# A change to a kernel

A Trainium2 kernel in Tile. Each change is traced through the code before it is run; then its result is given, and at the end why.

## The inputs

From the reference program:

~~~python
D_MODEL = 1024
BATCH = 1
SEQ = 512
DEPTH = 2
CHUNK = 64
QBLOCK = 128
HEAD_DIM = 64
EPS = 1e-6
H_FOX = 8
H_CHK = 8
N_LEFT_CHUNKS = 8
BAND = (N_LEFT_CHUNKS + 1) * CHUNK
REL_CLIP = 256
N_REL = CHUNK - 1 + REL_CLIP + 1
FORGET_BIAS = 3.0
H_SB = 8
H_MLA = 8
Q_LORA = 384
KV_LORA = 256
NOPE_DIM = 64
ROPE_DIM = 32
V_DIM = 64
ROPE_THETA = 10000.0
D_FF = 4 * D_MODEL
N_EVEN = (DEPTH + 1) // 2
N_ODD = DEPTH // 2
W_FOX = H_FOX * HEAD_DIM
W_CHK = H_CHK * HEAD_DIM
W_SB = H_SB * HEAD_DIM
W_MLA = H_MLA * V_DIM
SPLIT_AB = [W_FOX, W_FOX, W_FOX, H_FOX, W_CHK, W_CHK, W_CHK]
SPLIT_CD = [W_SB, W_SB, W_SB, Q_LORA, KV_LORA, ROPE_DIM]
IN_AB = sum(SPLIT_AB)
IN_CD = sum(SPLIT_CD)
MIX_AB = W_FOX + W_CHK
MIX_CD = W_SB + W_MLA
DEPTH_2 = 1
NORM_EPS = 1e-6
NEG_INF = -1e30
FORCE_SCORE = 1e9
DIFF_HEADS = 4
DIFF_VDIM = 2 * HEAD_DIM
DIFF_Q_BLOCK = 128
NSA_HEADS = 8
NSA_KV_GROUPS = 2
NSA_HPG = NSA_HEADS // NSA_KV_GROUPS
CMP_LEN = 32
CMP_STRIDE = 16
SEL_LEN = 64
WINDOW = 512
def setup_inputs(seed=0):
    out = dict(first_inputs(seed))
    for name, value in second_inputs(seed + 1).items():
        if name != "x":
            out[name + "_2"] = value
    return out
def setup_inputs(seed=0):
    import zlib
    import numpy as np
    out = dict(_drawn_inputs(seed))
    spreads = {}
    factors = {'rel_bias': 2.786,
     'q_norm': 8.0,
     'kv_norm': 5.384,
     'attn_norm_g_2': 4.949,
     'diff_subln_g_2': 7.46,
     'cmp_pe_k_2': 8.0,
     'cmp_pe_v_2': 3.51,
     'ffn_norm_g_2': 4.114,
     'final_norm_g_2': 2.808}
    for name, (base, spread) in spreads.items():
        noise = np.random.default_rng([zlib.crc32(name.encode()), seed]).standard_normal(out[name].shape)
        drawn = base * np.exp(spread * noise) if base else spread * noise
        out[name] = jnp.asarray(drawn.astype(out[name].dtype))
    for name, factor in factors.items():
        out[name] = (out[name] * factor).astype(out[name].dtype)
    return out
~~~

## The kernel

This version passes the check below. Parts that the changes do not touch are left out, as marked.

~~~python
import math
from contextlib import ExitStack, contextmanager
import numpy as np
import concourse.bacc as bacc
import concourse.bass as bass
import concourse.tile as tile
from concourse import mybir
from concourse.bass_utils import run_bass_kernel_spmd
F32 = mybir.dt.float32
F32R = mybir.dt.float32r
I32 = mybir.dt.int32
AF = mybir.ActivationFunctionType
ALU = mybir.AluOpType
AX = mybir.AxisListType
T = 512
D = 1024
NT = 4
KD = 8
BIG = 1e30
EPS = 1e-6
TWO_PI = 2 * math.pi
FF1 = 4096
# ... lines 23 to 28 stand in the diff
    def __init__(self):
        self.parts, self.index, self.off = [], {}, 0
    def _add(self, key, blocks, meta):
# ... lines 32 to 36 left out
        self.index[key] = (offs, meta)
    def stationary(self, key, w, cols=None):
        if cols is not None:
# ... lines 40 to 48 left out
    def moving(self, key, w, cols=None):
        if cols is not None:
# ... lines 51 to 60 left out
        self._add(key, [np.ascontiguousarray(b) for b in blocks], None)
# ... lines 62 to 74 left out
    pk = Packer()
# ... lines 76 to 189 left out
TABLE = {AF.Exp: "natural_log_exp_and_others", AF.Ln: "natural_log_exp_and_others", AF.Sin: "sin", AF.Silu: "silu"}
# ... lines 191 to 194 left out
        self.rec, self.eng = rec, eng
# ... lines 196 to 199 left out
class Recorder:
    ENG = ("tensor", "vector", "scalar", "gpsimd", "sync")
    def __init__(self, nc):
        self.nc, self.ops, self.hist, self.shift = nc, [], {}, 0
# ... lines 204 to 211 left out
    def later(self, k):
        old, self.shift = self.shift, k
        yield
        self.shift = old
# ... lines 216 to 228 left out
    def add(self, eng, name, args, kw):
        op = Op()
        op.eng, op.name, op.args, op.kw, op.n = eng, name, args, kw, len(self.ops)
# ... lines 232 to 239 left out
        op.acc = (reads, writes)
# ... lines 241 to 259 left out
        op.cost = self.cost(op)
        self.ops.append(op)
        return op
    def cost(self, op):
        n = max(size(a) for a in op.acc[1] + op.acc[0])
        out = op.args[0]
        psum = any(str(a.space).endswith(bass.MemoryType.PSUM) for a in op.acc[0])
        e = op.eng
        k = sum(isinstance(a, AP) for a in op.args[2:]) + sum(isinstance(a, AP) for a in op.kw.values())
        if op.name == "dma_start":
            return 450 if str(op.args[1].space).endswith(bass.MemoryType.DRAM) else 625
        if e == "tensor":
# ... lines 272 to 274 left out
            if op.args[2].dtype == F32:
                return max(4 * n / 2.4, 428)
            return n / 2.4 + 2.5
        if e == "scalar":
            return 93 + 0.833 * n - (40 if psum else 0) + 93 * k
        if e == "vector":
            if op.name == "reciprocal":
                return 67 + 6.3 * n
            if op.name in ("memset", "tensor_copy") or (op.name == "tensor_scalar" and not psum):
# ... lines 284 to 290 left out
            return 90 + 1.2 * n
        if op.name == "memset":
            return 36 + 0.83 * n
# ... lines 294 to 302 stand in the diff
        nc = self.nc
        if op.eng == "scalar" and op.name == "activation":
            t = TABLE.get(op.args[2])
            if t is not None and t != self.table:
                if t == TABLE[AF.Exp]:
                    nc.scalar.preload_act_table_set(t)
                self.table = t
        op.inst = getattr(getattr(nc, op.eng), op.name)(*op.args, **op.kw)
    def run(self, tc, reorder=True):
        ops = self.ops
        self.table = TABLE[AF.Exp]
        with tc.manual_schedule():
            self.nc.scalar.preload_act_table_set(self.table)
            for op in (self.schedule() if reorder else ops):
                self.issue(op)
    def sequence(self):
        first = math.inf
        for op in reversed(self.ops):
            op.prio = min([op.prio] + [self.ops[k].prio for k in op.succ])
            if op.group:
                op.prio = first = min(op.prio, first)
        return sorted(self.ops, key=lambda o: (o.prio, o.n))
    def schedule(self):
# ... lines 326 to 330 left out
        for op in ops:
            for d in op.deps:
                ops[d].succ.append(op.n)
            for t in op.tiles:
                users[t] = users.get(t, 0) + 1
        free = {tag: [0.0] * b for tag, b in self.bufs.items()}
        turn, at = {}, dict.fromkeys(self.bufs, 0)
        for rank, op in enumerate(self.sequence()):
# ... lines 339 to 343 left out
        at = dict.fromkeys(self.bufs, 0)
        held, done_at = set(), {}
        waiting = {tag: [] for tag in self.bufs}
        engs = self.ENG
# ... lines 348 to 354 stand in the diff
                heapq.heappush(pend[op.eng], (0.0, op.n))
        while len(order) < len(ops):
            best = None
            for e in engs:
                if avail[e]:
                    s = clock[e]
                elif pend[e]:
# ... lines 362 to 364 left out
                if best is None or s < best[0]:
                    best = (s, e)
            if best is None:
                raise RuntimeError("no instruction is ready: " + str({t: len(w) for t, w in waiting.items() if w}))
# ... lines 369 to 379 left out
            if short is not None:
                waiting[short].append(op.n)
                continue
            late = max([free[self.tag[t]][0] for t in need], default=0.0)
            if late > now:
                heapq.heappush(pend[e], (late, op.n))
# ... lines 386 to 394 left out
            cost = op.cost
            if e == "tensor":
                stat = self.region(op.args[1])
# ... lines 398 to 403 stand in the diff
            if op.name == "tensor_tensor_reduce":
                lat = dict.fromkeys(lat, 425)
            if op.name == "dma_start":
                nbytes = 4 * math.prod(n for _, n in op.args[0].ap)
                dma = max(dma, end + 650) + nbytes / 360
                end = dma
            op.end = end
            order.append(op)
            for k in op.succ:
                o = ops[k]
                o.ready = max(o.ready, end + lat.get(o.eng, 0))
# ... lines 415 to 417 left out
            for t in op.tiles:
                users[t] -= 1
                done_at[t] = max(done_at.get(t, 0.0), end + 200)
# ... lines 421 to 428 left out
class Net:
    def __init__(self, ctx, tc, pk, vec, cst, ins, out):
        self.tc = tc
        self.nc = self.rec = Recorder(tc.nc)
        self.pk, self.ins, self.out = pk, ins, out
        self.sb = ctx.enter_context(tc.tile_pool(name="sb", bufs=1))
        self.ps = ctx.enter_context(tc.tile_pool(name="ps", bufs=1, space=bass.MemoryType.PSUM))
        nc = self.nc
        self.n = 0
        vec, late = vec
# ... lines 439 to 457 left out
    def v(self, key, i=None):
        o, n = self.vec_at[key]
        return self.vt[:, o:o + n] if i is None else self.vt[:, o + i:o + i + 1]
    def c(self, key):
        o, n = self.cst_at[key]
        return self.ct[:, o:o + n]
# ... lines 464 to 466 left out
    def tl(self, tag, shape, dt=F32):
        self.n += 1
        bufs = self.BUFS.get(tag, 1)
        return self.rec.own(self.sb.tile(shape, dt, tag=tag, name=f"{tag}_{self.n}", bufs=bufs), tag, bufs)
    def psum(self, tag, shape=(128, 512)):
        self.n += 1
        bufs = self.PBUFS[tag]
        t = self.ps.tile(list(shape), F32, tag="ps" + tag, name=f"ps{tag}_{self.n}", bufs=bufs)
        return self.rec.own(t, "ps" + tag, bufs)
    def T(self):
        return self.tl("T", [128, 512])
    def pair(self, tag, w=512):
        return self.tl(tag, [128, 2, w], F32R)
    def small(self, n=4):
        return self.tl("sm" if n <= 16 else "sm32", [128, n])
# ... lines 482 to 485 left out
    def split(self, dst, src, scale=None):
        nc = self.nc
        hi, lo = dst[:, 0], dst[:, 1]
        if scale is None:
            nc.scalar.activation(hi, src, AF.Copy)
            nc.vector.tensor_tensor(lo, src, hi.bitcast(F32), ALU.subtract)
        else:
            nc.scalar.activation(hi, src, AF.Copy, scale=scale)
            nc.vector.scalar_tensor_tensor(lo, src, scale, hi.bitcast(F32), ALU.mult, ALU.subtract)
    def wblock(self, key, b):
        nc = self.nc
        off, w = self.pk.index[key][0][b]
        raw = self.tl("wr", [128, WB])[:, :w]
        hi = self.tl("wh", [128, WB], F32R)
        lo = self.tl("wl", [128, WB], F32R)
        nc.sync.dma_start(raw, self.ins["w"][off:off + 128 * w].rearrange("(p c) -> p c", p=128))
        nc.scalar.activation(hi[:, :w], raw, AF.Copy)
        nc.vector.tensor_tensor(lo[:, :w], raw, hi[:, :w].bitcast(F32), ALU.subtract)
        return hi, lo
    def gemm(self, key, mov, evac, ms=None):
        nc = self.nc
        kt, nm = self.pk.index[key][1]
        cur, blk = None, -1
        for m in range(nm):
            ps = self.psum("g")
            for k in range(kt):
                s = m * kt + k
                if s // 8 != blk:
                    blk = s // 8
                    cur = self.wblock(key, blk)
                c = slice(128 * (s % 8), 128 * (s % 8) + 128)
                hi, lo = cur[0][:, c], cur[1][:, c]
                nc.tensor.matmul(ps, hi, mov[k][:, 0], start=(k == 0), stop=False)
                nc.tensor.matmul(ps, hi, mov[k][:, 1], start=False, stop=False)
                nc.tensor.matmul(ps, lo, mov[k][:, 0], start=False, stop=(k == kt - 1))
            evac(m, ps)
    def gemm_tok(self, key, stat, evac, blk=None):
# ... lines 523 to 531 stand in the diff
                hi, lo = blk[k // nk][0][:, c], blk[k // nk][1][:, c]
                nc.tensor.matmul(ps[:, :n], stat[k][:, 0, ts], hi, start=(k == 0), stop=False)
                nc.tensor.matmul(ps[:, :n], stat[k][:, 0, ts], lo, start=False, stop=False)
                nc.tensor.matmul(ps[:, :n], stat[k][:, 1, ts], hi, start=False, stop=(k == kt - 1))
# ... lines 536 to 539 left out
    def move(self, dst, src):
        self.nc.sync.dma_start(dst.bitcast(F32), src.bitcast(F32))
    def square_add(self, acc, src, first, scale=None, tag="T"):
        nc = self.nc
        kw = {} if scale is None else {"scale": scale}
        if first:
            nc.scalar.activation(acc, src, AF.Square, **kw)
        else:
# ... lines 548 to 565 stand in the diff
    def rows(self, col, outs):
        nc = self.nc
        ps = self.psum("s")
        for i in range(NT):
            nc.tensor.transpose(ps[:, 128 * i:128 * i + 128], col[:, i:i + 1].to_broadcast([128, 128]), self.c("ident"))
        res = []
        for tag, f in outs:
            t = self.tl(tag, [128, 512])
            nc.scalar.activation(t, ps, AF.Copy, scale=f)
            res.append(t)
        return res
    def prep(self, m, gain, spill=False, sq=0):
        t = self.pair("h")
        self.split(t, self.x[m], scale=self.v(gain, m))
        self.h[m] = t
        if m == 0:
            self.acc = self.tl("acc", [128, 512])
        with self.rec.later(sq):
            self.square_add(self.acc, self.x[m], m == 0)
        if spill:
            self.spill(m)
# ... lines 587 to 593 stand in the diff
        self.nc.vector.tensor_tensor(x, ps, x, ALU.add)
    def scaled_pair(self, ps, rbc):
        t = self.tl("G", [128, 512])
        self.nc.vector.tensor_tensor(t, ps, rbc, ALU.mult)
        ab = self.pair("AB")
        self.split(ab, t)
        return ab
    def to_stack(self, ab):
        nc = self.nc
        q = self.tl("QS", [128, 2, 512], F32R)
        for u in range(2):
            r = slice(64 * u, 64 * u + 64)
# ... lines 606 to 608 left out
    def to_dup(self, ab):
        nc = self.nc
        res = []
        for u in range(2):
            k = self.pair("KK")
            r = slice(64 * u, 64 * u + 64)
            self.move(k[0:64], ab[r])
            self.move(k[64:128], ab[r])
            res.append(k)
        return res
    def scores(self, i, passes):
        nc = self.nc
        n = 128 * (i + 1)
        s = self.psum("s")
        for a, (st, mv) in enumerate(passes):
            nc.tensor.matmul(s[:, :n], st[:, 128 * i:128 * i + 128], mv[:, :n], start=(a == 0), stop=(a == len(passes) - 1))
        return s
    def softmax(self, i, passes, bias, gate=None):
# ... lines 627 to 630 left out
        m = self.small(4)
# ... lines 632 to 639 left out
    def turn(self, ps_list):
        nc = self.nc
        res = []
# ... lines 643 to 646 left out
                nc.tensor.transpose(pp[:, 128 * (i - j):128 * (i - j) + 128], ps_list[i][:, 128 * j:128 * j + 128], self.c("ident"))
# ... lines 648 to 662 left out
    def v_tiles(self, key, stat, rcol, extra=None, blk=None):
        nc = self.nc
        res = []
        def evac(i, ps):
            t = self.tl("V", [128, 4, 2, 64], F32R)
            src = ps[:, 0:256].rearrange("p (h d) -> p h d", h=4)
# ... lines 669 to 671 left out
            res.append(t)
            if extra is not None:
                extra(i, ps)
        self.gemm_tok(key, stat, evac, blk)
        return res
    def vhead(self, vt, u):
        return lambda j: vt[j][:, u].rearrange("p a d -> p (a d)")
    def qk(self, key, mov, rq, rk):
        res = [None, None]
        def evac(m, ps):
            ab = self.scaled_pair(ps, rq if m == 0 else rk)
            res[m] = ab
        self.gemm(key, mov, evac)
        return res
    def soft_head(self, passes, bias, v, dst, u, gate=None):
        ps_list = [self.softmax(i, passes, bias, gate) for i in range(NT)]
        pt = self.turn(ps_list)
        o = self.psum("o")
        self.av(o, pt, v)
        self.fold(o, dst, u)
    def finish_pair(self, t):
        o = self.pair("o")
        self.split(o, t)
        return o
    def out_proj(self, key, ops, last=None, before=None):
        def evac(m, ps):
            if before is not None:
                before(m)
            self.add_x(m, ps)
            if last is not None:
                self.prep(m, last)
            else:
                self.spill(m)
        if last is not None:
            self.start_norm()
        self.gemm(key, ops, evac)
    def out_part(self, key, ops):
        for m, ps in enumerate(self.gemm_iter(key, ops)):
# ... lines 710 to 717 stand in the diff
        return self.c("causal")[:, 384 - 128 * i:512]
    def even_mixer(self):
        nc = self.nc
        rbc, rbcq = self.finish_norm([("rbc", 1.0), ("rbcq", -0.125)])
        h = self.h
        z = self.small(32)
        def gates(i, ps):
            nc.vector.scalar_tensor_tensor(z[:, 8 * i:8 * i + 8], ps[:, 256:264], self.rcol[:, i:i + 1], self.v("bf"),
                                           ALU.mult, ALU.add)
        vt = self.v_tiles("fox_v0", h, self.rcol, gates, self.first)
        e = self.small(32)
        nc.scalar.activation(e, z, AF.Abs)
        nc.scalar.activation(e, e, AF.Exp, scale=-1.0)
        nc.scalar.activation(e, e, AF.Ln, bias=1.0)
        lf = self.small(32)
        nc.vector.scalar_tensor_tensor(lf, z, 0.0, e, ALU.min, ALU.subtract)
        ps = self.psum("s")
        tri = self.c2("tri", self.T()[:, 0:128])
        allones = self.T()[:, 0:128]
# ... lines 737 to 741 left out
        cum, ncum = self.small(32), self.small(32)
        nc.vector.tensor_scalar(cum, ps[:, 0:32], 1.0, None, ALU.mult)
        nc.vector.tensor_scalar(ncum, ps[:, 0:32], -1.0, None, ALU.mult)
        def fox_bias(hd):
            cps = self.psum("s")
            for i in range(NT):
                nc.tensor.transpose(cps[:, 128 * i:128 * i + 128], cum[:, 8 * i + hd:8 * i + hd + 1].to_broadcast([128, 128]),
                                    self.c("ident"))
            ck = self.T()
            nc.scalar.activation(ck, cps, AF.Copy)
            def bias(i):
# ... lines 753 to 755 left out
                nc.gpsimd.affine_select(b[:, n - 128:n], b[:, n - 128:n], pattern=[[-1, 128]], compare_op=ALU.is_ge,
                                        fill=BIG, base=0, channel_multiplier=1)
# ... lines 758 to 766 left out
        for kind, mk in (("fox", fox_bias), ("chk", chk_bias)):
            for t in range(4):
                if not (kind == "fox" and t == 0) and t % 2 == 0:
                    vt = self.v_tiles(f"{kind}_v{t // 2}", h, self.rcol)
                q, k = self.qk(f"{kind}_qk{t}", h, rbcq, rbc)
                qs = self.to_stack(q)
                kk = self.to_dup(k)
# ... lines 774 to 780 stand in the diff
                    self.soft_head(passes, mk(2 * t + u), self.vhead(vt, 2 * (t % 2) + u), ob, u)
                ops.append(self.finish_pair(ob))
        self.rec.flush()
        self.out_proj("out_ab1", ops[4:], "mlp0")
    def odd_mixer(self):
        nc = self.nc
        rbc, rbcq = self.finish_norm([("rbc", 1.0), ("rbcq", 0.125)])
        h = self.h
        ntri = self.tl("vcmp0", [128, 128], F32R)
        raw = self.c2("ntri", self.T()[:, 0:128])
        nc.scalar.activation(ntri, raw, AF.Copy)
# ... lines 792 to 794 left out
        for t in range(4):
            if t % 2 == 0:
                vt = self.v_tiles(f"sb_v{t // 2}", h, self.rcol)
            q, k = self.qk(f"sb_qk{t}", h, rbcq, rbc)
            ks = self.to_stack(k)
            qd = self.to_dup(q)
            ob = self.T()
# ... lines 802 to 805 left out
        def latent(key, n, mk, gain):
            acc = self.tl("acc", [128, 512])
            res = []
            def evac(m, ps):
                t = self.tl("G", [128, 512])
                nc.vector.tensor_tensor(t, ps, rbc, ALU.mult)
                o = mk()
                self.split(o, t, scale=self.v(gain, m))
# ... lines 814 to 820 stand in the diff
            nc.gpsimd.tensor_tensor(ck[0:32], C[0:32], rbc[0:32], ALU.mult)
            nc.gpsimd.tensor_scalar(sk[32:64], S[32:64], self.c("sgn")[32:64], 1.0, ALU.mult, ALU.mult)
            nc.gpsimd.tensor_tensor(sk[32:64], sk[32:64], rbc[32:64], ALU.mult)
# ... lines 824 to 826 left out
            self.split(krp[0:32], ck[0:32])
        self.gemm("kr", h, kr_evac)
        cq, rq = latent("cq", 384, lambda: self.pair("KK"), "qn")
        rqb, = self.rows(rq, [("rbcq", -(96.0 ** -0.5))])
        nc.gpsimd.tensor_tensor(C, C, rqb, ALU.mult)
        nc.gpsimd.tensor_tensor(S, S, rqb, ALU.mult)
        hold = {}
        def rope_evac(m, ps):
            hold[m] = ps
            if m == 1:
                hold["r"] = self.rope(hold[0], ps, C, S, "o")
        self.gemm("uq_rope", cq, rope_evac)
        r1, r2 = hold["r"]
        ckv, rkv = latent("ckv", 256, lambda: self.halves("V"), "kvn")
        rkb, = self.rows(rkv, [("rbc", 1.0)])
# ... lines 842 to 848 left out
        for t in range(4):
# ... lines 850 to 853 left out
            ob = self.T()
            for u in range(2):
                hd = 2 * t + u
                Q, K = self.pair("h"), self.pair("h")
                r = slice(64 * u, 64 * u + 64)
                self.move(Q[0:64], q[r])
                self.move(Q[64:80], r1[16 * hd:16 * hd + 16])
                self.move(Q[80:96], r2[16 * hd:16 * hd + 16])
                self.move(K[0:64], k[r])
                self.move(K[64:96], krp[0:32])
                passes = [(Q[0:96, 0], K[0:96, 0]), (Q[0:96, 0], K[0:96, 1]), (Q[0:96, 1], K[0:96, 0])]
# ... lines 865 to 871 stand in the diff
    def stick_head(self, ks, qd, v, dst, u, ntri, nones):
        nc = self.nc
        sp, at = [None] * NT, [None] * NT
# ... lines 875 to 877 left out
        for j in range(NT - 1, -1, -1):
            w = 512 - 128 * j
            z = self.psum("s")
# ... lines 881 to 884 left out
            nc.scalar.activation(e, e, AF.Exp, scale=-1.0)
            nc.scalar.activation(e, e, AF.Ln, bias=1.0)
            nc.vector.scalar_tensor_tensor(e, z[:, :w], 0.0, e, ALU.max, ALU.add)
            nc.gpsimd.affine_select(e[:, 0:128], e[:, 0:128], pattern=[[1, 128]], compare_op=ALU.is_gt, fill=0.0, base=0,
                                    channel_multiplier=-1)
            if j == 0:
                sp[0] = self.pair("pt0")
            s = sp[j]
            nc.gpsimd.tensor_scalar(s[:, 0], e, 1.0, 1.0, ALU.mult, ALU.mult)
            nc.vector.tensor_tensor(s[:, 1], e, s[:, 0].bitcast(F32), ALU.subtract)
            y = self.psum("p")
# ... lines 896 to 901 left out
            e = self.tl("P", [128, 512])[:, :w]
            nc.scalar.activation(e, y[:, :w], AF.Exp)
            nc.gpsimd.affine_select(e[:, 0:128], e[:, 0:128], pattern=[[1, 128]], compare_op=ALU.is_gt, fill=0.0, base=0,
# ... lines 905 to 907 left out
            nc.vector.tensor_tensor(a_[:, 1], e, a_[:, 0].bitcast(F32), ALU.subtract)
# ... lines 909 to 912 left out
    def sincos(self, pos, freq, tag="strip"):
# ... lines 914 to 926 left out
        nc.vector.tensor_tensor(nl, n, r, ALU.subtract)
# ... lines 928 to 940 left out
        nc.scalar.activation(C, nl, AF.Sin, scale=-1.0, bias=self.c("halfpi"))
# ... lines 942 to 945 left out
    def rope(self, pa, pb, c, s, tag):
        nc = self.nc
        res = []
        for x, y, op in ((pa, pb, ALU.subtract), (pb, pa, ALU.add)):
# ... lines 950 to 953 left out
            if tag is None:
                res.append(a)
                continue
            o = self.pair(tag)
            self.split(o, a)
            res.append(o)
        return res
    def mlp(self, layer, nxt, aside=None):
        nc = self.nc
        rbc, = self.finish_norm([("rbc", 1.0)])
        h = self.h
# ... lines 965 to 971 stand in the diff
                nc.vector.scalar_tensor_tensor(t, ps, 0.0, rbc, ALU.max, ALU.mult)
                nc.scalar.activation(t, t, AF.Square)
                hid.append(self.hidden(m, t))
# ... lines 975 to 982 left out
    def hidden(self, m, t):
        if m < 4:
            o = self.pair("KK")
            self.split(o, t)
            return o
        o = self.halves("V")
        self.split(o, t)
# ... lines 990 to 992 left out
    def prep2(self, m):
        nc = self.nc
        if m == 0:
            self.gg = self.tl("gg", [128, 8])
            nc.vector.tensor_tensor(self.gg, self.v("final1"), self.v("mix2"), ALU.mult)
            self.acc = self.tl("acc", [128, 512])
            self.acc2 = self.tl("P", [128, 512])
        t = self.pair("h")
        self.split(t, self.x[m], scale=self.gg[:, m:m + 1])
        self.h[m] = t
        self.square_add(self.acc, self.x[m], m == 0)
        self.square_add(self.acc2, self.x[m], m == 0, scale=self.v("final1", m))
        self.spill(m)
# ... lines 1006 to 1016 stand in the diff
        self.rcol = rcol
        rbc, rbcq = self.rows(rcol, [("rbc", 1.0), ("rbcq", -0.125)])
        C, S = self.cs
        ck = self.tl("X4", [128, 2, 512])
        cq = self.tl("X4", [128, 2, 512])
        for a, b in ((ck, rbc), (cq, rbcq)):
            nc.gpsimd.tensor_tensor(a[:, 0], C, b, ALU.mult)
            nc.gpsimd.tensor_tensor(a[:, 1], S, b, ALU.mult)
        rx, = self.rows(r1, [("strip", 1.0)])
        L = self.tl("P", [128, 256])
        nc.sync.dma_start(L, self.ins["late"][:, 0:256])
        la = self.small(64)
# ... lines 1029 to 1032 left out
        nc.scalar.activation(lam[:, 0:2], lam[:, 0:2], AF.Exp)
        lam_init = 0.8 - 0.6 * math.exp(-0.3 * 0)
        nc.vector.tensor_tensor(lam[:, 2:3], lam[:, 1:2], lam[:, 0:1], ALU.subtract)
# ... lines 1036 to 1038 left out
        def diff_operands(g, qtag, ktag):
            return (self.roped_stacks(f"dq{g}", h, cq, qtag), self.roped_dups(f"dk{g}", h, ck, ktag),
                    self.wide_v(f"dv{g}", h, rcol))
        def diff_heads(qs, kk, vd):
            for w in range(2):
                ps_list = []
                for i in range(NT):
                    n = 128 * (i + 1)
                    p0 = self.softmax(i, [(qs[w][:, 0], kk[2 * w][:, a]) for a in range(2)], self.causal)
                    p1, r = self.softmax(i, [(qs[w][:, 1], kk[2 * w + 1][:, a]) for a in range(2)], self.causal, "raw")
                    lr = self.small(4)
# ... lines 1050 to 1053 left out
                o = self.psum("o")
# ... lines 1055 to 1065 left out
        hold, kwin, ksel, raw = {}, [], [], {}
# ... lines 1067 to 1092 left out
        with self.rec.later(LATER):
# ... lines 1094 to 1114 left out
            hv = self.compress("v", raw["v"])
            next(hv)
            vt = self.v_tiles("nsa_v", h, rcol, gates)
            hv = next(hv)
            hk = self.compress("k", raw["k"])
# ... lines 1120 to 1124 left out
            late = self.tl("P", [128, 256])
# ... lines 1126 to 1128 left out
        def gate(b, act):
            def evac(m, pz):
                z, e = act(m), self.tl("G", [128, 512])
                nc.vector.tensor_tensor(z, pz, rbc, ALU.mult)
                nc.scalar.activation(e, z, AF.Abs)
                nc.scalar.activation(e, e, AF.Exp, scale=-1.0)
                nc.scalar.activation(e, e, AF.Ln, bias=1.0)
                nc.vector.scalar_tensor_tensor(z, z, 0.0, e, ALU.min, ALU.subtract)
                nc.scalar.activation(z, z, AF.Exp)
            return evac
        part = []
        def part_tile(m):
            if m < 4:
                return self.tl("V", [128, 512])
            if m % 2 == 0:
                hold["part"] = self.tl("AB", [128, 2, 512])
            return hold["part"][:, m % 2]
        ops = []
        def nsa_heads(g, qs):
            vcmp, kcmp = hold["cmp"]
            pc = None
            for v in range(2):
                ob = self.T()
                for w in range(2):
                    u = 2 * v + w
                    hd = 4 * g + u
                    o = self.psum("o")
                    for br, kk in ((1, ksel[g]), (2, kwin[g])):
                        q = qs[v][:, w]
# ... lines 1158 to 1161 left out
                    if pc is None:
                        pc = self.cmp_probs(g, qs, kcmp, gt)
                    for a in range(2):
                        nc.tensor.matmul(o, vcmp[g][32 * u:32 * u + 32], pc[32 * u:32 * u + 32, a], start=False, stop=(a == 1))
                    self.fold(o, ob, w)
# ... lines 1167 to 1181 stand in the diff
            if m % 2 == 0:
                hold["sg"] = self.tl("X4", [128, 2, 512])
            sg.append(hold["sg"][:, m % 2])
            return sg[m]
        with self.rec.later(LATER):
# ... lines 1187 to 1189 left out
        def merge(m, py):
            t = self.T()
            nc.vector.tensor_tensor(t, py, sg[m], ALU.mult)
            nc.gpsimd.tensor_tensor(t, t, part[m], ALU.add)
            o = self.pair("KK" if m < 4 else "QS" if m < 6 else "AB")
            self.split(o, t)
            mer.append(o)
        self.rec.flush()
# ... lines 1198 to 1202 left out
    def gemm_iter(self, key, mov):
        nc = self.nc
        kt, nm = self.pk.index[key][1]
        cur, blk = None, -1
        for m in range(nm):
            ps = self.psum("g")
            for k in range(kt):
                s = m * kt + k
                if s // 8 != blk:
                    blk = s // 8
                    cur = self.wblock(key, blk)
                c = slice(128 * (s % 8), 128 * (s % 8) + 128)
# ... lines 1215 to 1218 left out
            yield ps
    def subln(self, o, factor):
        nc = self.nc
# ... lines 1222 to 1228 stand in the diff
        return self.finish_pair(y)
    def roped(self, key, h, cs):
        ps = []
# ... lines 1232 to 1234 left out
    def roped_stacks(self, key, h, cs, tag):
        nc = self.nc
        a, b = self.roped(key, h, cs)
        res = []
        for v in range(2):
            q = self.pair(tag)
            for w in range(2):
                r = slice(32 * (2 * v + w), 32 * (2 * v + w) + 32)
# ... lines 1243 to 1245 left out
            res.append(q)
        return res
    def roped_dups(self, key, h, cs, tag):
        nc = self.nc
        a, b = self.roped(key, h, cs)
        res = []
        for u in range(4):
            k = self.pair(tag)
            r = slice(32 * u, 32 * u + 32)
# ... lines 1255 to 1257 left out
            res.append(k)
        return res
    def wide_v(self, key, stat, rcol):
        nc = self.nc
        res = []
        def evac(i, ps):
            t = self.tl("V", [128, 2, 2, 128], F32R)
            src = ps[:, 0:256].rearrange("p (h d) -> p h d", h=2)
# ... lines 1266 to 1271 left out
    def compress(self, n, src):
# ... lines 1273 to 1281 left out
        ps = self.psum("g")
# ... lines 1283 to 1290 left out
        act = self.tl("P", [128, 512])
        e, y = act[0:62, 0:256], act[0:62, 256:512]
        nc.scalar.activation(e, ps[0:62, 0:256], AF.Exp, scale=-1.0)
        nc.scalar.activation(y, ps[0:62, 0:256], AF.Copy)
# ... lines 1295 to 1297 left out
        ps = self.psum("g")
        for m in range(2):
            nc.tensor.transpose(ps[:, 64 * m:64 * m + 62], y[:, 128 * m:128 * m + 128], self.c("ident")[0:62, 0:62])
        hid = self.tl("P", [128, 2, 2, 32])
# ... lines 1302 to 1305 left out
    def cmp_tiles(self, hk, hv, late):
        nc = self.nc
        w2 = {}
        for n in "kv":
            a, b = self.late_at[f"w2{n}"]
            w2[n] = late[:, a - 256:a - 256 + b].rearrange("p (m d) -> p m d", m=2)
        vcmp = []
        for g in range(2):
            rep = self.tl("strip", [128, 2, 4, 32])
            for u in range(4):
                nc.vector.tensor_copy(rep[:, :, u], hv[:, :, g])
            ps = self.psum("g")
            for m in range(2):
                nc.tensor.matmul(ps[:, 0:64], rep[:, m].rearrange("p u c -> p (u c)"), w2["v"][:, m], start=(m == 0), stop=(m == 1))
            t = self.tl(f"vcmp{g}", [128, 128], F32R)
            nc.scalar.activation(t[:, 0:64], ps[:, 0:64], AF.Copy)
            nc.vector.tensor_tensor(t[:, 64:128], ps[:, 0:64], t[:, 0:64].bitcast(F32), ALU.subtract)
            vcmp.append(t)
# ... lines 1324 to 1344 stand in the diff
        for i in range(NT):
            nc.vector.tensor_tensor(p4[:, i], s4[:, i], cm[:, i:i + 1].to_broadcast([128, 4, 32]), ALU.add)
        p3 = p.rearrange("p (a c) -> p a c", c=32)
        m, sm = self.small(16), self.small(16)
        nc.vector.tensor_reduce(m, p3, axis=AX.X, op=ALU.min)
        nc.vector.tensor_tensor(p3, p3, m.unsqueeze(2).to_broadcast([128, 16, 32]), ALU.subtract)
        nc.scalar.activation(p, p, AF.Exp, scale=-1.0)
        nc.vector.tensor_reduce(sm, p3, axis=AX.X, op=ALU.add)
        r = self.small(16)
# ... lines 1354 to 1358 left out
        pp = self.psum("p")
        for i in range(NT):
            nc.tensor.transpose(pp[:, 128 * i:128 * i + 128], p[:, 128 * i:128 * i + 128], self.c("ident"))
        t = self.halves("P")
        self.split(t, pp)
        return t
    def swiglu(self, nxt):
        nc = self.nc
        rbc, = self.finish_norm([("rbc", 1.0)])
        h = self.h
        for s in range(3):
# ... lines 1370 to 1372 left out
            for m, pg in enumerate(gw):
                t = self.T()
                nc.vector.tensor_tensor(t, pg, rbc, ALU.mult)
                nc.scalar.activation(t, t, AF.Silu)
                nc.gpsimd.tensor_tensor(t, t, rbc, ALU.mult)
                pu = next(uw)
# ... lines 1379 to 1385 left out
    def load(self, sq):
        nc = self.nc
        nc.sync.dma_start(self.vt, self.ins["vec"])
        self.start_norm()
        self.first = []
        for m in range(KD):
            self.fetch(m)
            if m % 4 == 0:
# ... lines 1394 to 1402 stand in the diff
            self.acc = self.tl("acc", [128, 512])
        if m < KD - 1:
            self.square_add(self.acc, self.x[m], m == 0)
            nc.scalar.activation(self.x[m], self.x[m], AF.Copy, scale=self.v("final2", m))
    def finish(self):
        nc = self.nc
        last = KD - 1
        sq = self.T()
# ... lines 1411 to 1417 stand in the diff
            nc.sync.dma_start(self.out[128 * m:128 * m + 128], self.x[m])
    def dump(self):
        for m in range(KD):
            self.fetch(m)
# ... lines 1422 to 1428 stand in the diff
        self.mlp(0, lambda m: self.prep(m, "mix1", True), lambda: self.tables("p1", "freq1"))
        self.odd_mixer()
        self.mlp(1, self.prep2, lambda: self.tables("p2", "freq2"))
# ... lines 1432 to 1434 left out
    def run_part(self, s):
        if s == "m0":
            self.even_mixer()
        elif s == "f0":
            self.refresh("mlp0")
            self.mlp(0, lambda m: None)
        elif s == "m1":
# ... lines 1442 to 1444 left out
        elif s == "m2":
# ... lines 1446 to 1451 left out
        elif s == "f2":
# ... lines 1453 to 1455 left out
    def refresh(self, gain):
        self.start_norm()
        for m in range(KD):
            self.fetch(m)
            self.prep(m, gain, gain in ("mix0", "mix1"))
# ... lines 1461 to 1468 left out
    pk, (vec, late), cst = pack_weights(i), pack_vectors(i), constants()
# ... lines 1470 to 1484 left out
def build(pk, vec, cst, arrays, stages=None, reorder=True, **tck):
# ... lines 1486 to 1493 left out
    nc.rec = net.rec
    return nc
def kernel(**inputs):
    pk, vec, cst, arrays = arrange(inputs)
# ... lines 1498 to 1500 left out
~~~

## The check

Each version is built for the chip and then run in the instruction-level simulator with its race detector on. The run must end, and the outputs must be finite and agree with the reference within bounds. A version can fail by a data race, a semaphore race, a deadlock, NaN or inf, wrong values, a read of memory that it has not written, or a refusal by the build. The simulator fills memory that was never written with NaN and refuses most reads of bytes that still belong to an earlier tile. Tile gives a tile its slot at its first write; tiles of one tag take their slots in the order in which the code first writes them, while other ready work may be reordered; a deadlock over slots is found when the kernel is built. The race detector takes semaphore waits and drains, with what follows from them, as order. Queue order serves between TensorE's matmuls and transposes, except in the row-tile case below; on another engine it does not order a compute instruction's write after an earlier compute instruction's read, whatever the distance. It also counts as data races, when nothing orders them, two engines on one PSUM bank and 32-partition quadrant, reads included; two matmuls from different row tiles of one tiling mode into one bank and quadrant; and two Pool instructions in which different Q7 cores both read or both write the same 16 partitions, the cores being counted from each operand's start partition. A wait on an engine's compute instruction covers its earlier compute instructions. Most reads of SBUF or PSUM bytes last written under another tensor's name are refused, padding included.

## Change 1, to the kernel above

~~~diff
--- before.py
+++ after.py
@@ -23,6 +23,8 @@
 FF2 = 2816
 WB = 1120
 LATER = 2000
+FILL0 = 300
+FILL1 = 150
 OUT0 = (0, 2, 3, 3)
 OUT1 = (2, 2, 2, 2)
 class Packer:
@@ -294,9 +296,9 @@
         return 958 if n <= 4 else 60 + 2.3 * n
     LAT = {
         "tensor": dict(vector=197, scalar=197, gpsimd=197, sync=200),
-        "vector": dict(tensor=245, scalar=130, gpsimd=155, sync=150),
-        "scalar": dict(tensor=275, vector=142, gpsimd=170, sync=170),
-        "gpsimd": dict(tensor=135, vector=70, scalar=75, sync=100),
+        "vector": dict(tensor=245, scalar=130, gpsimd=155, sync=150, vector=127),
+        "scalar": dict(tensor=275, vector=142, gpsimd=170, sync=170, scalar=143),
+        "gpsimd": dict(tensor=135, vector=70, scalar=75, sync=100, gpsimd=110),
         "sync": dict(tensor=950, vector=910, scalar=910, gpsimd=910, sync=910),
     }
     def issue(self, op):
@@ -348,7 +350,7 @@
         clock = dict.fromkeys(engs, 0.0)
         pend = {e: [] for e in engs}
         avail = {e: [] for e in engs}
-        dma, last = 0.0, None
+        dma, last, table = 0.0, None, TABLE[AF.Exp]
         order = []
         for op in ops:
             if not op.left:
@@ -398,6 +400,9 @@
                 if stat != last:
                     cost = max(cost, 107)
                 last = stat
+            elif op.name == "activation" and TABLE.get(op.args[2], table) != table:
+                table = TABLE[op.args[2]]
+                cost += 1280
             end = now + cost
             clock[e] = end
             lat = self.LAT[e]
@@ -523,9 +528,9 @@
         nc = self.nc
         kt, n = self.pk.index[key][1]
         nk = WB // n
-        blk = blk or [self.wblock(key, b) for b in range(len(self.pk.index[key][0]))]
+        first, blk = blk is not None, blk or [self.wblock(key, b) for b in range(len(self.pk.index[key][0]))]
         for i in range(NT):
-            ps = self.psum("g")
+            ps = self.psum("p" if first and i == 3 else "g")
             ts = slice(128 * i, 128 * i + 128)
             for k in range(kt):
                 c = slice(n * (k % nk), n * (k % nk) + n)
@@ -548,18 +553,19 @@
             t = self.tl(tag, [128, 512])
             nc.scalar.activation(t, src, AF.Square, **kw)
             nc.gpsimd.tensor_tensor(acc, acc, t, ALU.add)
-    def mean_cols(self, acc, n):
+    def mean_cols(self, acc, n, eps=None):
         nc = self.nc
         ps = self.psum("s")
         for i in range(NT):
             nc.tensor.matmul(ps[:, i:i + 1], acc[:, 128 * i:128 * i + 128], self.c("ones"), start=True, stop=True)
         ms = self.small()
-        nc.vector.tensor_scalar(ms, ps[:, 0:4], 1.0 / n, None, ALU.mult)
+        if eps is None:
+            nc.vector.tensor_scalar(ms, ps[:, 0:4], 1.0 / n, None, ALU.mult)
+        else:
+            nc.vector.tensor_scalar(ms, ps[:, 0:4], 1.0 / n, eps, ALU.mult, ALU.add)
         return ms
-    def rsqrt(self, ms):
-        nc = self.nc
-        t = self.small()
-        nc.vector.tensor_scalar(t, ms, EPS, None, ALU.add)
+    def rsqrt(self, t):
+        nc = self.nc
         r = self.small()
         nc.gpsimd.tensor_tensor(r, t, self.c("mhalf"), ALU.pow)
         return r
@@ -587,7 +593,7 @@
     def start_norm(self):
         self.h = [None] * KD
     def finish_norm(self, outs):
-        self.rcol = self.rsqrt(self.mean_cols(self.acc, D))
+        self.rcol = self.rsqrt(self.mean_cols(self.acc, D, EPS))
         return self.rows(self.rcol, outs)
     def add_x(self, m, ps, tag="x"):
         x = self.fetch(m, tag)
@@ -710,8 +716,8 @@
             self.add_x(m, ps, "P")
             self.spill(m)
             yield
-    def fill(self, work, n):
-        with self.rec.later(LATER):
+    def fill(self, work, n, shift):
+        with self.rec.later(shift):
             for _ in range(n):
                 next(work, None)
     def causal(self, i):
@@ -774,7 +780,7 @@
                 if kind == "chk":
                     if t == 0:
                         half = self.out_part("out_ab0", ops[:4])
-                    self.fill(half, OUT0[t])
+                    self.fill(half, OUT0[t], FILL0)
                 ob = self.T()
                 for u in range(2):
                     passes = [(qs[:, u], kk[u][:, 0]), (qs[:, u], kk[u][:, 1])]
@@ -814,7 +820,7 @@
                 self.square_add(acc, t, m == 0, tag="G")
                 res.append(o)
             self.gemm(key, h, evac)
-            return res, self.rsqrt(self.mean_cols(acc, n))
+            return res, self.rsqrt(self.mean_cols(acc, n, EPS))
         krp = self.pair("KK")
         def kr_evac(m, ps):
             ck, sk = self.tl("G", [128, 512]), self.tl("G", [128, 512])
@@ -865,7 +871,7 @@
                 self.soft_head(passes, lambda i: chm[:, 384 - 128 * i:512], self.vhead(vt, 2 * (t % 2) + u), ob, u)
             if t == 0:
                 half = self.out_part("out_cd0", ops[:4])
-            self.fill(half, OUT1[t])
+            self.fill(half, OUT1[t], FILL1)
             ops.append(self.finish_pair(ob))
         self.rec.flush()
         self.out_proj("out_cd1", ops[4:], "mlp1")
@@ -965,7 +971,7 @@
         for s in range(4):
             hid = []
             if s == 3 and aside is not None:
-                with self.rec.later(3000):
+                with self.rec.later(100):
                     aside()
             def up_evac(m, ps):
                 t = self.T()
@@ -1006,11 +1012,12 @@
     def hybrid_mixer(self):
         nc = self.nc
         h = self.h
-        r1 = self.rsqrt(self.mean_cols(self.acc, D))
+        r1 = self.rsqrt(self.mean_cols(self.acc, D, EPS))
         m2 = self.mean_cols(self.acc2, D)
         t = self.small()
         nc.vector.tensor_tensor(t, m2, r1, ALU.mult)
         nc.vector.tensor_tensor(t, t, r1, ALU.mult)
+        nc.vector.tensor_scalar(t, t, EPS, None, ALU.add)
         r2 = self.rsqrt(t)
         rcol = self.tl("rcol", [128, 4])
         nc.vector.tensor_tensor(rcol, r1, r2, ALU.mult)
@@ -1167,15 +1174,14 @@
                 ops.append(self.finish_pair(ob))
         with self.rec.later(LATER):
             qs1 = self.roped_stacks("nq1", h, cq, "X4")
+            hk = next(hk)
             yw, zw = self.gemm_iter("ya", aops), self.gemm_iter("mg0", h)
             for m in range(KD):
                 part.append(part_tile(m))
                 gate(0, lambda m: part[m])(m, next(zw))
+                if m == 0:
+                    hold["cmp"] = self.cmp_tiles(hk, hv, late)
                 nc.vector.tensor_tensor(part[m], next(yw), part[m], ALU.mult)
-                if m == 0:
-                    hk = next(hk)
-                if m == 1:
-                    hold["cmp"] = self.cmp_tiles(hk, hv, late)
         nsa_heads(0, qs0)
         sg = []
         def sg_tile(m):
@@ -1222,7 +1228,7 @@
         y, s = self.T(), self.T()
         nc.scalar.activation(y, o, AF.Copy)
         nc.scalar.activation(s, o, AF.Square)
-        ms = self.mean_cols(s, 128)
+        ms = self.mean_cols(s, 128, EPS)
         r = self.rsqrt(ms)
         rb, = self.rows(r, [("T", factor)])
         nc.vector.scalar_tensor_tensor(y, y, self.v("subln", 0), rb, ALU.mult, ALU.mult)
@@ -1324,21 +1330,27 @@
         ps = self.psum("g")
         for m in range(2):
             nc.tensor.matmul(ps[0:64, 0:64], w2["k"][:, m], hk[:, m].rearrange("p g c -> p (g c)"), start=(m == 0), stop=(m == 1))
-        kcmp = self.tl("kcmp", [128, 2, 64], F32R)
-        for d in (0, 64):
-            nc.scalar.activation(kcmp[d:d + 64, 0], ps[0:64, 0:64], AF.Copy)
-        for d in (0, 64):
-            nc.vector.tensor_tensor(kcmp[d:d + 64, 1], ps[0:64, 0:64], kcmp[0:64, 0].bitcast(F32), ALU.subtract)
+        kcmp = [self.tl(tag, [128, 2, 224], F32R) for tag in ("acc", "rbcq")]
+        for g, k in enumerate(kcmp):
+            nc.vector.memset(k, 0.0)
+            src, c = ps[0:64, 32 * g:32 * g + 32], slice(96, 128)
+            for d in (0, 64):
+                nc.scalar.activation(k[d:d + 64, 0, c], src, AF.Copy)
+            for d in (0, 64):
+                nc.vector.tensor_tensor(k[d:d + 64, 1, c], src, k[0:64, 0, c].bitcast(F32), ALU.subtract)
         return vcmp, kcmp
     def cmp_probs(self, g, qs, kcmp, gt):
         nc = self.nc
         s = self.psum("s")
+        for u in range(4):
+            for a in range(2):
+                nc.tensor.matmul(s, kcmp[g][:, a, 96 - 32 * u:224 - 32 * u], qs[u // 2][:, u % 2],
+                                 start=(u == 0 and a == 0), stop=(u == 3 and a == 1))
+        p = self.tl("P", [128, 512])
+        nc.scalar.activation(p, s, AF.Copy)
+        s = self.psum("s")
         for i in range(NT):
-            for u in range(4):
-                for a in range(2):
-                    nc.tensor.matmul(s[:, 128 * i + 32 * u:128 * i + 32 * u + 32], qs[u // 2][:, u % 2, 128 * i:128 * i + 128],
-                                     kcmp[:, a, 32 * g:32 * g + 32], start=(a == 0), stop=(a == 1))
-        p = self.tl("P", [128, 512])
+            nc.tensor.transpose(s[:, 128 * i:128 * i + 128], p[:, 128 * i:128 * i + 128], self.c("ident"))
         p4 = p.rearrange("p (i u c) -> p i u c", i=4, u=4)
         s4 = s.rearrange("p (i u c) -> p i u c", i=4, u=4)
         cm = self.cmask.rearrange("p (i c) -> p i c", i=4)
@@ -1394,9 +1406,19 @@
                 self.first.append(self.wblock("fox_v0", m // 4))
             if m == 1:
                 nc.sync.dma_start(self.ct, self.ins["cst"])
+        acc = [self.tl("acc", [128, 512]), self.tl("P", [128, 512])]
         for m in range(KD):
-            self.prep(m, "mix0", sq=sq)
+            t = self.h[m] = self.pair("h")
+            self.split(t, self.x[m], scale=self.v("mix0", m))
+            with self.rec.later(sq):
+                a = acc[m % 2]
+                t = a if m < 2 else self.T()
+                nc.scalar.activation(t, self.x[m], AF.Square)
+                if m >= 2:
+                    (nc.vector if m % 2 else nc.gpsimd).tensor_tensor(a, a, t, ALU.add)
             self.x[m] = None
+        nc.vector.tensor_tensor(acc[0], acc[0], acc[1], ALU.add)
+        self.acc = acc[0]
     def last_sq(self, m):
         nc = self.nc
         if m == 0:
@@ -1411,7 +1433,7 @@
         nc.scalar.activation(sq, self.x[last], AF.Square)
         nc.vector.tensor_tensor(self.acc, self.acc, sq, ALU.add)
         nc.scalar.activation(self.x[last], self.x[last], AF.Copy, scale=self.v("final2", last))
-        r, = self.rows(self.rsqrt(self.mean_cols(self.acc, D)), [("rbc", 1.0)])
+        r, = self.rows(self.rsqrt(self.mean_cols(self.acc, D, EPS)), [("rbc", 1.0)])
         for m in range(KD):
             e = nc.gpsimd if m % 3 == 2 else nc.vector
             e.tensor_tensor(self.x[m], self.x[m], r, ALU.mult)
@@ -1422,7 +1444,7 @@
             self.nc.sync.dma_start(self.out[128 * m:128 * m + 128], self.x[m])
     def run(self, stages=None):
         st = lambda s: stages is None or s in stages
-        self.load(60 if stages is None else 0)
+        self.load(120 if stages is None else 0)
         if stages is not None:
             return self.run_part(stages)
         self.even_mixer()
~~~

### Trace

1. The hunks, in order.
 - Constants FILL0 and FILL1.
 - `LAT` gains same-engine entries for vector, scalar and gpsimd.
 - `schedule` gains a `table` variable and a 1280 cost.
 - `gemm_tok` takes its fourth PSUM tile from tag "p" when a block list is passed.
 - `mean_cols` takes `eps`, and `rsqrt` loses its add.
 - `finish_norm`, `latent`, `subln`, `finish` and `r1` pass EPS, while `m2` does not and `t` gains an explicit add.
 - `fill` takes a shift (300 or 150 for 2000), and `aside` moves from 3000 to 100.
 - `hk = next(hk)` and `cmp_tiles` move earlier.
 - `kcmp` becomes two [128, 2, 224] F32R tiles in tags "acc" and "rbcq".
 - `cmp_probs` computes transposed scores, copies them and transposes them back.
 - `load` keeps two square accumulators, "acc" and "P".
 - `run` passes 120.

2. LAT. The readers are `o.ready = max(o.ready, end + lat.get(o.eng, 0))` and the `dict.fromkeys(lat, 425)` variant. Both accept a new key. The estimated ready time moves, and with it the order that `schedule` returns can move; semaphores are Tile's. This closes.

3. The table cost. `elif op.name == "activation" and TABLE.get(op.args[2], table) != table` hangs off `if e == "tensor"`. Activations pass their function third, for example `activation(hi, src, AF.Copy)`. Copy is absent from TABLE, so the default equals `table` and nothing is added. `issue` keeps its own `self.table`, so the loads actually emitted depend on final order as before. This closes.

4. `first, blk = blk is not None, blk or [...]`. The right side is a tuple evaluated before assignment, so `first` sees the old `blk`. With `self.first` it is True, and for i = 0, 1, 2 the tag is "g", for i = 3 it is "p". `stick_head` already calls `self.psum("p")`, so the PBUFS key exists. The default shape is (128, 512), and `gates` reads columns 256 to 264, inside it. One extra "p" tile is used before any attention "p" tile and is released after its evac, so it holds no cycle.

5. The eps move. Old: ms = sum/n, then t = ms + EPS, then pow. New: `tensor_scalar(ms, ps[:, 0:4], 1.0 / n, eps, ALU.mult, ALU.add)`, which is the same value with immediates and one PSUM input. Is any caller of `rsqrt` missed? The printed callers are finish_norm, latent, r1, r2, subln and finish. For r2, t = m2·r1·r1, and the added `tensor_scalar(t, t, EPS, None, ALU.add)` puts eps after the products, as the old rsqrt did. `m2` keeps `eps=None`, so eps is not doubled. The values hold.

6. Shifts. `sequence` gives `op.prio = min([op.prio] + successors)` and sorts by (prio, n), so producers precede users whatever the shift. Could a smaller shift interleave tiles of one tag so that slots lock? `out_part` takes tags "g", "P", "wr", "wh" and "wl". The tile order is fixed by rank in that sequence, but lines 339 to 343 and 386 to 394, which carry the slot rule, are left out. A smaller shift brings deferred work nearer program order. That leaves a modest unknown, with no printed failure.

7. The move of `hk`. The old order at m = 0 was gate, next(yw), next(hk), with cmp_tiles at m = 1. Now next(hk) comes before the iterators run at all, since both generators are lazy, and cmp_tiles comes after `next(zw)` has been consumed by gate and before `next(yw)`. In cmp_tiles "g" is taken three times, each read before long, and the zw tile's last read precedes it in code. `hv`, `late` and `hk` are bound earlier in the same function. `nsa_heads(0, qs0)` reads `hold["cmp"]` after the loop. This closes.

8. kcmp storage. 2·224·4 = 1792 bytes, against 2048 for [128, 512] F32 in "acc" and "rbcq", so the slots do not grow. Who else is live in those slots? In hybrid_mixer the tile `self.acc` is last read by `mean_cols` for r1 and the tile `rbcq` in the `cq` loop on gpsimd; after them `compress` takes both tags for its weight tiles, last read by its matmuls. All these ends precede cmp_tiles in code. The next "acc" tile in printed code is made by a `prep` at its m == 0; the merge tail, lines 1198 to 1202, is left out, but `self.rec.flush()` stands before it. No cycle appears.

9. kcmp contents. `memset(k, 0.0)` covers 128 partitions and all 448 columns under the new name. Columns 96 to 128 of plane 0 are then written for d = 0 and 64, and plane 1 is the residual reading `k[0:64, 0, c]`, written by the d = 0 copy. The subtraction reads one PSUM and one SBUF tensor, so the one-PSUM-input limit holds. Windows: u = 0 is 96:224, so data sits at output rows 0 to 31; u = 1 is 64:192, rows 32 to 63; u = 3 is 0:128, rows 96 to 127. All are inside 224 and initialised.

10. Is a memset on an F32R tile legal? Other vector and gpsimd instructions write F32R outputs, such as `nc.vector.tensor_tensor(lo, ...)` and `nc.gpsimd.tensor_scalar(s[:, 0], ...)`. Whether memset takes that dtype is not shown by a printed line; lines 792 to 794 that build `nones` are left out, and the Trainium skill does not say. Zero is exact in any rounding. This stays the main build unknown.

11. The score matmuls. Eight matmuls write one whole bank, with `start` only at u = 0, a = 0 and `stop` at u = 3, a = 1. The Trainium skill's PSUM page says the first matmul clears the bank's bits over its quadrants and the later ones add. All have M = 128, N = 512. For row block u, only window u is nonzero, so it receives k_u times q_u and zeros from the others. The contraction pairs the 128 stacked rows of q with the duplicated kcmp, as before. Both operands are F32R.

12. The return path. `activation(p, s, AF.Copy)` fills all of p, then a second "s" tile receives four 128 by 128 transposes. Element [token, 128i + 32u + c] lands where `s4` with (i u c) expects it. `p4[:, i]` then overwrites p, which the transposes read; that is an ordinary tile dependency. The first "s" tile is dead after the copy, so even one slot suffices. The final transpose gives rows 32u + c, matching `vcmp[g][32 * u:32 * u + 32]`.

13. `load`. m = 0 squares into acc[0], m = 1 into acc[1]. m = 4 squares into a T tile and gpsimd adds to acc[0]; m = 7 goes to vector and acc[1]. The final add joins both, giving all eight squares. `t` is rebound only after the split. The add outside `later` pulls its predecessors' priority down through the min, keeping the order topological. `self.acc` is set before finish_norm. Nothing is unwritten.

14. Weighing. The riskiest new access is the stationary window into kcmp; it closes on `nc.vector.memset(k, 0.0)` and the offsets 96 − 32u. Left over are the F32R memset at build and slot order under the new shifts, neither contradicted by a printed line. The forecast is a pass.

Verdict before the run: it passes the check (chance of passing: 69 in 100).

### Result

The version was refused by the build.

~~~text
AssertionError: memset: ap has dtype dt.float32r, which MEMSET cannot write (the compiler back end fails NEFF generation with NCC_IXCG864, an ISA check); memset a float32 bitcast of the access pattern instead, ap.bitcast(dt.float32), which fills it with the constant's float32 bits (a float32r matmul truncates the low 12 mantissa bits of whatever the tile holds)
  line 1520, in kernel: nc = build(pk, vec, cst, arrays)
  line 1515, in build: net.rec.run(tc, reorder)
  line 319, in run: self.issue(op)
  line 312, in issue: op.inst = getattr(getattr(nc, op.eng), op.name)(*op.args, **op.kw)
~~~

## Trying a fix

Step 10 of the trace left this open as the main build unknown. The message settles it: MEMSET cannot write dt.float32r, the dtype that `self.tl(tag, [128, 2, 224], F32R)` gives `k`, so `nc.vector.memset(k, 0.0)` needs the float32 bitcast that the message names.

~~~diff
--- before.py
+++ after.py
@@ -1333,5 +1333,5 @@
         kcmp = [self.tl(tag, [128, 2, 224], F32R) for tag in ("acc", "rbcq")]
         for g, k in enumerate(kcmp):
-            nc.vector.memset(k, 0.0)
+            nc.vector.memset(k.bitcast(F32), 0.0)
             src, c = ps[0:64, 32 * g:32 * g + 32], slice(96, 128)
             for d in (0, 64):
~~~

The bitcast keeps all 448 four-byte columns under the same tile name, and zero has zero low mantissa bits, so the float32r matmuls read exact zeros. The kernel already bitcasts slices of its F32R tiles to F32. The build stopped at this instruction, so slot order under the new shifts, PSUM sharing and the race checks remain untested; a second fault hidden behind this one is the main risk. Chance of passing: 66 in 100.

The patched version passed the check.

The run confirms the cause: with the operand viewed as float32 the build goes through and the check passes; the patched version was not run on a chip. The patch cures the fault, adds no order and keeps the whole change, zero fill included. The pass covers the hunks together and proves none alone.

## Why change 1 failed

The deciding rule comes from the build's message: MEMSET takes the dtype of its access pattern, and float32r is not one that it can write. Before the change no fill was needed: `kcmp` held only its 64 data columns per plane, all written by `activation` and `tensor_tensor`. The windows made the fill necessary, since they run from column 0 to 223 while only columns 96 to 127 receive data.

On a chip. The build refuses this version, so no program exists and nothing reaches a chip.

The trace in hindsight. Step 10 reached the right line and asked the right question, then left it open, and step 14 counted it as a leftover under a forecast of a pass. Its argument was that other vector and gpsimd instructions, such as `nc.gpsimd.tensor_scalar(s[:, 0], ...)`, write F32R outputs. Those are arithmetic instructions; they give no licence for a fill of a constant. "Zero is exact in any rounding" speaks of values, while the build tests the operand's dtype. Step 14 also closed the stationary window, its riskiest access, on `nc.vector.memset(k, 0.0)`, the very line whose legality step 10 had left open.

The printed code gave reason for care: it writes `.bitcast(F32)` where an F32R tile is read on VectorE, as in `hi.bitcast(F32)`, and `move` copies with `dst.bitcast(F32)`. No other printed call of `memset` targets an F32R tile, so the new line had no printed precedent.

The closures about the windows, the eps move and the square accumulators agree with the pass of the patched version.

To carry over. When a change adds a `memset` on a tile allocated as F32R, check the dtype of the operand as written: MEMSET refuses float32r, and arithmetic instructions that write F32R say nothing about it.
